# A change to a kernel

A Trainium2 kernel in raw Bass. Each change is traced through the code before it is run; then its result is given, and at the end why.

## The inputs

From the reference program:

~~~python
D_MODEL = 1024
BATCH = 1
SEQ = 256
DEPTH = 2
DEC_BATCH = 8
DEC_SEQ = 4
PAST_LEN = 2048
PAGE_SIZE = 128
CHUNK = 128
N_GROUPS_A = 8
D_A = 1024
GROUP_A = D_A // N_GROUPS_A
D_B = 1024
CONV_W = 3
D_PLE = 256
N_KEYS = 128
N_EXPERTS = N_KEYS * N_KEYS
PEER_HEADS = 8
D_QUERY = 256
D_HALF = D_QUERY // 2
TOPK = 16
PEER_BLOCK = 256
EPS = 1e-6
D_IN = 2 * D_A + 3 * D_B + 2 * D_MODEL
kernel_name = 'hybrid_gmlp_shortconv_peer_decoder_step'
_drawn_inputs = setup_inputs
def setup_inputs(seed: int = 0) -> dict:
    key = jax.random.key(seed)
    ks = jax.random.split(key, 32)
    f32 = jnp.float32
    nrm = lambda k, s, sc: (jax.random.normal(k, s, f32) * sc).astype(f32)
    gain = lambda k, s: 1.0 + 0.02 * jax.random.normal(k, s, f32)
    return {
        'x_prompt': nrm(ks[0], (BATCH, SEQ, D_MODEL), 1.0),
        'x_sample': nrm(ks[1], (DEC_BATCH, DEC_SEQ, D_MODEL), 1.0),
        'state_conv': nrm(ks[2], (DEPTH, DEC_BATCH, CONV_W - 1, D_B), 1.0),
        'p_prompt': nrm(ks[3], (DEPTH, BATCH, SEQ, D_PLE), 1.0),
        'p_sample': nrm(ks[4], (DEPTH, DEC_BATCH, DEC_SEQ, D_PLE), 1.0),
        'ln1': gain(ks[5], (DEPTH, D_MODEL)),
        'w_in': nrm(ks[6], (DEPTH, D_MODEL, D_IN), D_MODEL ** -0.5),
        'ln_v': gain(ks[7], (DEPTH, D_A)),
        'w_s': nrm(ks[8], (DEPTH, N_GROUPS_A, CHUNK, CHUNK), CHUNK ** -0.5),
        'b_s': gain(ks[9], (DEPTH, N_GROUPS_A, CHUNK)),
        'conv_w': nrm(ks[10], (DEPTH, CONV_W, D_B), CONV_W ** -0.5),
        'w_a': nrm(ks[11], (DEPTH, D_A, D_MODEL), D_A ** -0.5),
        'w_b': nrm(ks[12], (DEPTH, D_B, D_MODEL), D_B ** -0.5),
        'w_o': nrm(ks[13], (DEPTH, D_MODEL, D_MODEL), D_MODEL ** -0.5),
        'ln2': gain(ks[14], (DEPTH, D_MODEL)),
        'w_q': nrm(ks[15], (DEPTH, D_MODEL, PEER_HEADS * D_QUERY), D_MODEL ** -0.5),
        'k1': nrm(ks[16], (DEPTH, N_KEYS, D_HALF), D_HALF ** -0.5),
        'k2': nrm(ks[17], (DEPTH, N_KEYS, D_HALF), D_HALF ** -0.5),
        'u_tab': nrm(ks[18], (DEPTH, N_EXPERTS, D_MODEL), D_MODEL ** -0.5),
        'v_tab': nrm(ks[19], (DEPTH, N_EXPERTS, D_MODEL), PEER_HEADS ** -0.5),
        'ln3': gain(ks[20], (DEPTH, D_MODEL)),
        'w_pg': nrm(ks[21], (DEPTH, D_MODEL, D_MODEL), D_MODEL ** -0.5),
        'w_ple': nrm(ks[22], (DEPTH, D_PLE, D_MODEL), D_PLE ** -0.5),
        'ln_f': gain(ks[23], (D_MODEL,)),
    }
def setup_inputs(seed=0):
    import zlib
    import numpy as np
    out = dict(_drawn_inputs(seed))
    spreads = {}
    factors = {'ln3': 19.532, 'ln_f': 8.435}
    for name, (base, spread) in spreads.items():
        noise = np.random.default_rng([zlib.crc32(name.encode()), seed]).standard_normal(out[name].shape)
        drawn = base * np.exp(spread * noise) if base else spread * noise
        out[name] = __import__('jax').numpy.asarray(drawn.astype(out[name].dtype))
    for name, factor in factors.items():
        out[name] = (out[name] * factor).astype(out[name].dtype)
    return out
~~~

## The kernel

This version passes the check below. Parts that the changes do not touch are left out, as marked.

~~~python
import concourse.bass as bass
from concourse import mybir
from contextlib import ExitStack
P = 128
DEPTH = 2
D = 1024
C = D // P
SEQ, DEC_B, DEC_S = 256, 8, 4
DEC = DEC_B * DEC_S
T = SEQ + DEC
CHUNK = 128
GROUPS = 8
HEADS = 8
KEYS = 128
TOPK = 16
D_PLE = 256
CP = D_PLE // P
EPS = 1e-6
TT = 96
NT = T // TT
ROUTES = NT * HEADS
EXT = 2 + SEQ + DEC_B * (2 + DEC_S)
SEGS = ["v", "u", "c", "x", "b", "ga", "gb"]
Q_IN = 0
Q_A = 14
Q_B = 16
Q_O = 18
Q_Q = 20
Q_U = 24
Q_V = Q_U + KEYS // 4
Q_PG = Q_V + KEYS // 4
Q_PLE = Q_PG + 2
QUADS = Q_PLE + 1
UNITS = 4 * QUADS
U_TOP = 12
U_ONLY = 2
U_MIX = KEYS // 4 - U_TOP - U_ONLY
E_MIX = 4 * (U_TOP + U_ONLY)
EVACS = UNITS - KEYS
NORMS = 4
PREPS = 7
F32 = mybir.dt.float32
F32R = mybir.dt.float32r
U32 = mybir.dt.uint32
ALU = mybir.AluOpType
ACT = mybir.ActivationFunctionType
AX = mybir.AxisListType
LOWEST = -3.0e38
def hybrid_trunk(nc, stream, x_in, pe_in, conv_in, gains_in, ws_in, ws_blk_in, bias_in, keys_in,
                 y_out, conv_out, v_out):
    ctx = ExitStack()
    with ctx:
        def sb(name, shape, dt, where=ctx):
            return where.enter_context(nc.sbuf_tensor(name, shape, dt))
        def sem(name):
            return ctx.enter_context(nc.semaphore(name))
        raw = sb("raw", [P, 4, D], F32)
        w_hi = sb("w_hi", [P, 2, D], F32R)
        w_lo = sb("w_lo", [P, 2, D], F32R)
        h_hi = sb("h_hi", [P, C, T], F32R)
        h_lo = sb("h_lo", [P, C, T], F32R)
        gains = sb("gains", [P, DEPTH, 8, C], F32)
        iota = sb("iota", [P, P], F32)
        ident = sb("ident", [P, P], F32)
        ones = sb("ones", [P, P], F32)
        eps = sb("eps", [P, 1], F32)
        routeT = sb("routeT", [P, 3, T], F32)
        hot1 = sb("hot1", [P, 4, P], F32)
        hot2 = sb("hot2", [P, 4, P], F32)
        act_u = sb("act_u", [P, 2, T], F32)
# ... lines 71 to 84 left out
        after = sb("after", [P, C, 2 + 2 * DEC_B], F32, mixer)
        mixer.close()
        routing = ExitStack()
        scores = sb("scores", [TT, ROUTES, 2, KEYS], F32, routing)
        row = sb("row", [TT, 2, KEYS], F32, routing)
        top = sb("top", [TT, TOPK], F32, routing)
        cut = sb("cut", [TT, 2, KEYS], F32, routing)
        cand = sb("cand", [TT, TOPK, TOPK], F32, routing)
        cand2 = sb("cand2", [TT, TOPK, TOPK], F32, routing)
        hit = sb("hit", [TT, 2, TOPK, TOPK], F32, routing)
        best = sb("best", [TT, 2, TOPK], F32, routing)
        besti = sb("besti", [TT, 2, TOPK], U32, routing)
        bestf = sb("bestf", [TT, 2, TOPK], F32, routing)
        pick = sb("pick", [TT, TOPK], U32, routing)
        pick2 = sb("pick2", [TT, 2, TOPK], U32, routing)
        pickf = sb("pickf", [TT, 2, TOPK], F32, routing)
        route = sb("route", [TT, 3, ROUTES, TOPK], F32, routing)
        total = sb("total", [TT, ROUTES], F32, routing)
        keys = sb("keys", [P, 2, KEYS], F32, routing)
        routing.close()
        front.close()
        mat = sb("mat", [P, KEYS, T], F32)
        sq = ext[:, :, 0:T]
        ps = ctx.enter_context(nc.psum_tensor("ps", [P, 8, 512], F32))
        x_keep = nc.dram_tensor("x_keep", (P, C * T), F32, kind="Internal").ap()
        raw_in = [sem(f"raw_in{j}") for j in range(4)]
        hi = sem("hi")
        lo = sem("lo")
        mm = sem("mm")
        evac = sem("evac")
        passed = sem("passed")
# ... lines 116 to 134 left out
        mix_ok = sem("mix_ok")
# ... lines 136 to 140 left out
        s_used = sem("s_used")
# ... lines 142 to 146 left out
        ex_ok = sem("ex_ok")
        rt_w = sem("rt_w")
        rT_ok = sem("rT_ok")
        rT_in = sem("rT_in")
        one_ok = sem("one_ok")
        hot_ok = sem("hot_ok")
        g_ok = sem("g_ok")
        g_used = sem("g_used")
        au_used = sem("au_used")
        m_hi = sem("m_hi")
        m_lo = sem("m_lo")
        block = ctx.enter_context(nc.Block())
        def flat(ap):
            return ap.rearrange("p a b -> p (a b)")
        def sample(ap):
            return ap.rearrange("p c (b s) -> p c b s", b=DEC_B)
        def unit_ap(tensor, k):
            return tensor[:, bass.ds(k, 1), :].rearrange("p o n -> p (o n)")
        @block.sync
        def _(sp):
            quads = stream.rearrange("(q j) p n -> j q p n", j=4)
            for j in range(4):
                sp.dma_start(raw[:, j, :], quads[j, 0]).then_inc(raw_in[j], 16)
            with sp.Fori(1, DEPTH * QUADS) as q:
                free = [sp.snap(q * 4 + (j - 3)) for j in range(4)]
                for j in range(4):
                    src = quads[j][bass.ds(q, 1)].rearrange("o p n -> (o p) n")
                    sp.wait_ge(lo, free[j])
                    sp.dma_start(raw[:, j, :], src).then_inc(raw_in[j], 16)
        @block.gpsimd
        def _(pool):
            pool.dma_start(gains[:, :, :, :], gains_in).then_inc(gains_got, 16)
            pool.dma_start(x[:, :, :], x_in).then_inc(x_got, 16)
            pool.iota(iota[:, :], [[1, P]], base=0, channel_multiplier=0,
                      allow_small_or_imprecise_dtypes=True).then_inc(const_pool, 1)
            pool.wait_ge(const_dve, 3)
            pool.affine_select(ident[:, :], ident[:, :], [[-1, P]], ALU.is_equal, 0.0, base=0,
                               channel_multiplier=1).then_inc(const_pool, 1)
            with pool.Fori(0, DEPTH) as L:
# ... lines 186 to 189 left out
                pool.dma_start(ws[:, :, :], ws_in[bass.ds(L, 1)].rearrange("o p g t -> (o p) g t")
                               ).then_inc(mixw_got, 16)
                pool.dma_start(bias[:, :, :], bias_in[bass.ds(L, 1)]).then_inc(mixw_got, 16)
                pool.dma_start(prev[:, :, :, :].rearrange("p c b s -> p (c b s)"),
                               conv_in[bass.ds(L, 1)].rearrange("o p c b s -> (o p) (c b s)")
# ... lines 195 to 211 left out
                pool.sem_inc(passed, 1)
                pool.dma_start(conv_out[bass.ds(L, 1)].rearrange("o p c s -> (o p) (c s)"),
                               flat(after[:, :, :])).then_inc(out_c, 16)
                pool.wait_ge(s_used, L * GROUPS + GROUPS)
                pool.sem_inc(passed, 1)
                pool.dma_start(keys[:, :, :], keys_in[bass.ds(L, 1)].rearrange("o p h k -> (o p) h k")
                               ).then_inc(keys_got, 16)
                pool.wait_ge(x_new, L * 3 + 2)
                pool.sem_inc(passed, 1)
                pool.dma_start(x_keep, flat(x[:, :, :])).then_inc(kept, 16)
                pool.wait_ge(rT_in, L + 1)
                pool.sem_inc(passed, 1)
                pool.memset(mat[:, E_MIX:KEYS, :], 1.0).then_inc(one_ok, 1)
                pool.wait_ge(m_lo, L * KEYS + KEYS)
                pool.sem_inc(passed, 1)
                pool.dma_start(flat(x[:, :, :]), x_keep).then_inc(back, 16)
                pool.dma_start(z[:, 0:CP, :], pe_in[bass.ds(L, 1)].rearrange("o p c t -> (o p) c t")
                               ).then_inc(pe_got, 16)
# ... lines 230 to 236 left out
        def _(act):
            for _ in range(4):
                act.nop().then_inc(evac, 1)
            act.wait_ge(const_dve, 3)
            act.wait_ge(x_got, 16)
            with act.Fori(0, DEPTH) as L:
                q0 = act.snap(L * QUADS)
                u0 = act.snap(L * UNITS)
                def split(q, j):
                    act.wait_ge(raw_in[j], (q0 + q) * 16 + 16)
                    act.activation(w_hi[:, j % 2, :], raw[:, j, :], ACT.Copy).then_inc(hi, 1)
                def step(q, j, last=False):
                    act.wait_ge(mm, u0 + q * 4 + (j + 1))
                    if not last:
                        split(q + (j + 2) // 4, (j + 2) % 4)
                def segment(q_first, quads, evacuate):
                    with act.Fori(0, quads) as i:
                        for j in range(4):
                            step(i + q_first, j)
                            evacuate(i, j).then_inc(evac, 1)
                def squares(n, src):
                    act.activation(sq, src, ACT.Square).then_inc(sq_ok, 1)
                def mean_root(n):
                    act.wait_ge(ss_ok, L * NORMS + n)
                    act.activation(root[:, :], ps[:, 4, 0:T], ACT.Sqrt, bias=eps[:, 0:1],
                                   scale=1.0 / D).then_inc(rt_ok, 1)
                def upper(dst, src):
                    act.activation(dst, src, ACT.Copy).then_inc(op_hi, 1)
                def to_z(first, func):
                    def evacuate(i, j):
                        return act.activation(unit_ap(z, i * 4 + (first + j)), ps[:, j, 0:T], func)
                    return evacuate
# ... lines 269 to 296 left out
                segment(Q_B, 2, to_z(16, ACT.Copy))
                act.wait_ge(mix_ok, L + 1)
                upper(h_hi[:, :, :], t_op[:, :, :])
                segment(Q_O, 2, to_z(24, ACT.Copy))
# ... lines 301 to 307 left out
                for g in range(ROUTES // 2):
                    act.wait_ge(sc_ok, L * (ROUTES // 2) + (g + 1))
                    act.activation(scores[:, 2 * g:2 * g + 2, :, :].rearrange("p a b k -> p (a b k)"),
                                   ps[0:TT, 4 + g % 4, :], ACT.Copy).then_inc(sc_in, 1)
                def to_mat(i, j):
                    return act.activation(unit_ap(mat, i * 4 + j), ps[:, j, 0:T], ACT.Gelu_apprx_tanh)
                act.wait_ge(kept, L * 16 + 16)
                segment(Q_U, U_TOP, to_mat)
                act.wait_ge(top_ok, L + 1)
                act.activation(route[:, 2, :, :].rearrange("p r k -> p (r k)"),
                               route[:, 2, :, :].rearrange("p r k -> p (r k)"), ACT.Exp).then_inc(ex_ok, 1)
                def to_mat2(i, j):
                    return act.activation(unit_ap(mat, i * 4 + (4 * U_TOP + j)), ps[:, j, 0:T],
                                          ACT.Gelu_apprx_tanh)
                segment(Q_U + U_TOP, U_ONLY, to_mat2)
                with act.Fori(0, U_MIX) as i:
                    for j in range(4):
                        step(i + (Q_U + U_TOP + U_ONLY), j)
                        act.wait_ge(au_used, L * (4 * U_MIX) + i * 4 + (j + 1))
                        act.activation(act_u[:, j % 2, :], ps[:, j, 0:T], ACT.Gelu_apprx_tanh).then_inc(evac, 1)
                def mat_upper(e, j):
                    act.activation(h_hi[:, j, :], unit_ap(mat, e), ACT.Copy).then_inc(m_hi, 1)
                act.wait_ge(au_used, L * (4 * U_MIX) + (4 * U_MIX + 2))
                act.wait_ge(g_used, L * (T // 4) + (T // 4 + 2))
                mat_upper(0, 0)
                mat_upper(1, 1)
                with act.Fori(0, KEYS // 4 - 1) as i:
# ... lines 335 to 349 left out
                for j in range(4):
                    step(Q_PLE, j, last=(j >= 2))
                    for k in range(2):
                        a = act.activation(z[:, 16 + 2 * j + k, :], ps[:, (2 * j + k) % 4, 0:T], ACT.Copy)
                    a.then_inc(evac, 1)
            act.wait_ge(x_new, DEPTH * 3 + 1)
            act.activation(sq, x[:, :, :], ACT.Square).then_inc(sq_ok, 1)
            act.wait_ge(ss_ok, DEPTH * NORMS + 1)
            act.activation(root[:, :], ps[:, 4, 0:T], ACT.Sqrt, bias=eps[:, 0:1], scale=1.0 / D).then_inc(rt_ok, 1)
        @block.vector
        def _(dve):
            dve.memset(ones[:, :], 1.0).then_inc(const_dve, 1)
            dve.memset(ident[:, :], 1.0).then_inc(const_dve, 1)
            dve.memset(eps[:, :], EPS).then_inc(const_dve, 1)
            for _ in range(2):
# ... lines 365 to 370 left out
            def norm(gain_of, n, src):
                dve.wait_ge(rt_ok, n)
                dve.reciprocal(root[:, :], root[:, :])
                dve.drain()
                for c in range(C):
                    t = dve.scalar_tensor_tensor(out=t_op[:, c, :], in0=src[:, c, :], scalar=gain_of(c),
                                                 in1=root[:, :], op0=ALU.mult, op1=ALU.mult)
                t.then_inc(nt_ok, 1)
                dve.drain()
            with dve.Fori(0, DEPTH) as L:
                u0 = dve.snap(L * UNITS)
                def split(q, j):
                    dve.wait_ge(hi, u0 + q * 4 + (j + 1))
                    dve.tensor_tensor(w_lo[:, j % 2, :], raw[:, j, :], w_hi[:, j % 2, :].bitcast(F32),
                                      ALU.subtract).then_inc(lo, 1)
                def ahead(q, j):
                    split(q + (j + 2) // 4, (j + 2) % 4)
                def segment(q_first, quads):
                    dve.sem_inc(passed, 1)
                    with dve.Fori(0, quads) as i:
                        for j in range(4):
                            ahead(i + q_first, j)
                def gain(kind):
                    return lambda c: gains[:, bass.ds(L, 1), kind, c:c + 1].rearrange("p o c -> p (o c)")
                def evacuated(quads):
                    dve.wait_ge(evac, L * EVACS + (4 + 4 * quads))
                def lower(n, dst, src, upper_half):
                    dve.wait_ge(op_hi, L * PREPS + n)
                    dve.tensor_tensor(dst, src, upper_half.bitcast(F32), ALU.subtract).then_inc(op_lo, 1)
# ... lines 400 to 425 left out
                N = EXT - 2
# ... lines 427 to 438 left out
                dve.tensor_tensor(sample(z[:, 32:40, SEQ:T]), sample(z[:, 32:40, SEQ:T]),
                                  sample(tap[:, :, 2 + SEQ:EXT])[:, :, :, 0:DEC_S], ALU.mult).then_inc(ab_ok, 1)
                dve.drain()
                segment(11, 3)
# ... lines 443 to 451 left out
                dve.wait_ge(out_v, L * 16 + 16)
                dve.tensor_tensor(t_op[:, :, :], z[:, 0:8, :], z[:, 16:24, :], ALU.add).then_inc(mix_ok, 1)
                lower(4, h_lo[:, :, :], t_op[:, :, :], h_hi[:, :, :])
                segment(Q_O, 2)
                evacuated(Q_O + 2)
                dve.tensor_tensor(x[:, :, :], x[:, :, :], z[:, 24:32, :], ALU.add).then_inc(x_new, 1)
                dve.drain()
                norm(gain(2), L * NORMS + 3, x)
                lower(5, h_lo[:, :, :], t_op[:, :, :], h_hi[:, :, :])
                segment(Q_Q, 4)
                def top16(dst, idx, src, spare):
                    dve.max(dst[:, 0:8], src)
                    dve.drain()
                    dve.max_index(idx[:, 0:8], dst[:, 0:8], src)
                    dve.match_replace(spare, dst[:, 0:8], src, LOWEST)
                    dve.drain()
                    dve.max(dst[:, 8:16], spare)
                    dve.drain()
                    dve.max_index(idx[:, 8:16], dst[:, 8:16], spare)
                def choose(r):
                    dve.tensor_copy(row[:, :, :], scores[:, bass.ds(r, 1), :, :].rearrange("p o h k -> p (o h) k"))
                    dve.drain()
                    for half in range(2):
                        top16(best[:, half, :], besti[:, half, :], row[:, half, :], cut[:, half, :])
                    dve.drain()
                    dve.tensor_copy(bestf[:, :, :], besti[:, :, :])
                    dve.tensor_tensor(cand[:, :, :], best[:, 0, :].unsqueeze(2).to_broadcast([TT, TOPK, TOPK]),
                                      best[:, 1, :].unsqueeze(1).to_broadcast([TT, TOPK, TOPK]), ALU.add)
                    dve.drain()
                    top16(top[:, :], pick[:, :], flat(cand[:, :, :]), flat(cand2[:, :, :]))
                    dve.drain()
                    dve.tensor_scalar(pick2[:, 0, :], pick[:, :], 4, None, ALU.logical_shift_right)
                    dve.tensor_scalar(pick2[:, 1, :], pick[:, :], 15, None, ALU.bitwise_and)
                    dve.drain()
                    dve.tensor_copy(pickf[:, :, :], pick2[:, :, :])
                    dve.drain()
                    for half in range(2):
                        dve.tensor_tensor(hit[:, half, :, :],
                                          pickf[:, half, :].unsqueeze(2).to_broadcast([TT, TOPK, TOPK]),
                                          iota[0:TT, 0:TOPK].unsqueeze(1).to_broadcast([TT, TOPK, TOPK]), ALU.is_equal)
                    dve.drain()
                    for half in range(2):
                        dve.tensor_tensor(hit[:, half, :, :], hit[:, half, :, :],
                                          bestf[:, half, :].unsqueeze(1).to_broadcast([TT, TOPK, TOPK]), ALU.mult)
                    dve.drain()
                    dve.tensor_reduce(route[:, 0:2, bass.ds(r, 1), :].rearrange("p h o k -> p h (o k)"),
                                      hit[:, :, :, :], AX.X, ALU.add)
                    dve.tensor_scalar(route[:, 2, bass.ds(r, 1), :].rearrange("p o k -> p (o k)"), top[:, :],
                                      top[:, 0:1], None, ALU.subtract)
                dve.wait_ge(sc_in, L * (ROUTES // 2) + ROUTES // 2)
                dve.sem_inc(passed, 1)
                with dve.Fori(0, U_TOP) as i:
                    for j in range(4):
                        ahead(i + Q_U, j)
                        if j % 2 == 1:
                            choose(i * 2 + j // 2)
                dve.drain().then_inc(top_ok, 1)
                segment(Q_U + U_TOP, 1)
                dve.wait_ge(ex_ok, L + 1)
                dve.tensor_reduce(total[:, :], route[:, 2, :, :], AX.X, ALU.add)
                dve.drain()
                dve.reciprocal(total[:, :], total[:, :])
                dve.drain()
                dve.tensor_tensor(route[:, 2, :, :], route[:, 2, :, :],
                                  total[:, :].unsqueeze(2).to_broadcast([TT, ROUTES, TOPK]), ALU.mult)
                dve.drain().then_inc(rt_w, 1)
                segment(Q_U + U_TOP + 1, U_ONLY - 1)
                dve.wait_ge(rT_ok, L + 1)
                for k in range(3):
                    dve.tensor_copy(routeT[:, k, :], ps[:, 4 + k, 0:T])
                dve.drain().then_inc(rT_in, 1)
                def one_hots(g):
                    for k in range(4):
                        def col(a):
                            return routeT[:, a, bass.ds(g * 4 + k, 1)]
                        dve.tensor_scalar(hot1[:, k, :], iota[:, :], col(0), col(2), ALU.is_equal, ALU.mult)
                        dve.tensor_scalar(hot2[:, k, :], iota[:, :], col(1), None, ALU.is_equal)
                    dve.drain().then_inc(hot_ok, 1)
                dve.wait_ge(one_ok, L + 1)
                dve.sem_inc(passed, 1)
                with dve.Fori(0, U_MIX) as i:
                    for j in range(4):
                        g = i * 4 + j
                        one_hots(g)
                        ahead(i + (Q_U + U_TOP + U_ONLY), j)
                        dve.wait_ge(evac, L * EVACS + g + (4 * (Q_U + U_TOP + U_ONLY) + 5))
                        tile = unit_ap(mat, i * 4 + (E_MIX + j))
                        dve.tensor_tensor(tile, tile, act_u[:, j % 2, :], ALU.mult).then_inc(au_used, 1)
                        dve.drain()
                        dve.wait_ge(g_ok, L * (T // 4) + g + 1)
                        part = mat[:, :, bass.ds(g * 4, 4)]
                        dve.tensor_tensor(part, part, ps[:, 4 + j % 2, :].rearrange("p (k e) -> p e k", k=4),
                                          ALU.mult).then_inc(g_used, 1)
                        dve.drain()
                def mat_lower(e, j):
                    dve.wait_ge(m_hi, L * KEYS + e + 1)
                    dve.tensor_tensor(h_lo[:, j, :], unit_ap(mat, e), h_hi[:, j, :].bitcast(F32),
                                      ALU.subtract).then_inc(m_lo, 1)
                mat_lower(0, 0)
                mat_lower(1, 1)
                with dve.Fori(0, KEYS // 4 - 1) as i:
                    for j in range(4):
                        ahead(i + Q_V, j)
                        mat_lower(i * 4 + (j + 2), (j + 2) % 4)
                for j in range(4):
                    ahead(Q_PG - 1, j)
                    if j < 2:
                        mat_lower(KEYS - 2 + j, j + 2)
                dve.wait_ge(mm, u0 + 4 * Q_PG)
                dve.wait_ge(back, L * 16 + 16)
                for c in range(C):
# ... lines 563 to 572 left out
                dve.drain()
                dve.tensor_tensor(x[:, :, :], x[:, :, :], z[:, 16:24, :], ALU.add).then_inc(x_new, 1)
                dve.drain()
            norm(lambda c: gains[:, 0, 7, c:c + 1], DEPTH * NORMS + 1, x)
        @block.tensor
        def _(pe):
            pe.wait_ge(const_dve, 3)
            pe.wait_ge(const_pool, 2)
            def sum_squares(n):
                pe.wait_ge(sq_ok, n)
                for c in range(C):
                    m = pe.matmul(ps[:, 4, 0:T], ones[:, :], sq[:, c, :], start=(c == 0), stop=(c == C - 1))
                m.then_inc(ss_ok, 1)
            with pe.Fori(0, DEPTH) as L:
                u0 = pe.snap(L * UNITS)
                e0 = pe.snap(L * EVACS)
                def product(out, w, j, col, rhs_hi, rhs_lo, first, last):
                    wh = w_hi[:, j % 2, col:col + P]
                    wl = w_lo[:, j % 2, col:col + P]
                    pe.matmul(out, wh, rhs_hi, start=first, stop=False)
                    pe.matmul(out, wh, rhs_lo, start=False, stop=False)
                    return pe.matmul(out, wl, rhs_hi, start=False, stop=last)
                def unit(q, j, evac_q, a_hi, a_lo):
                    pe.wait_ge(lo, u0 + q * 4 + (j + 1))
                    pe.wait_ge(evac, e0 + evac_q * 4 + (j + 1))
                    for c in range(C):
                        m = product(ps[:, j, 0:T], None, j, c * P, a_hi[:, c, :], a_lo[:, c, :], c == 0, c == C - 1)
                    m.then_inc(mm, 1)
                def segment(q_first, quads, a_hi=h_hi, a_lo=h_lo, skipped=0):
                    pe.sem_inc(passed, 1)
                    with pe.Fori(0, quads) as i:
                        for j in range(4):
                            unit(i + q_first, j, i + (q_first - skipped), a_hi, a_lo)
                def operand(n):
                    pe.wait_ge(op_lo, L * PREPS + n)
# ... lines 608 to 624 left out
                for g in range(GROUPS):
                    if g >= 4:
                        pe.wait_ge(s_used, L * GROUPS + (g - 3))
                    out = ps[:, 4 + g % 4, 0:T]
                    pe.matmul(out, ones[0:1, :], bias[0:1, g, :], start=True, stop=False)
# ... lines 630 to 632 left out
                    pe.matmul(out[:, SEQ:T], v_tok[0:DEC, 2, g * P:g * P + P], ws_blk[:, g, :],
                              start=False, stop=True).then_inc(s_ok, 1)
                segment(8, 6)
                operand(2)
# ... lines 637 to 644 left out
                pe.wait_ge(keys_got, L * 16 + 16)
                pe.wait_ge(evac, e0 + (4 + 4 * (Q_Q + 4)))
                for r in range(ROUTES):
                    g, tile, head = r // 2, r // HEADS, r % HEADS
                    if r % 2 == 0 and g >= 4:
                        pe.wait_ge(sc_in, L * (ROUTES // 2) + (g - 3))
                    for half in range(2):
                        at = r % 2 * 2 * KEYS + half * KEYS
# ... lines 653 to 659 left out
                for k in range(3):
                    for tile in range(NT):
                        m = pe.transpose(ps[:, 4 + k, tile * TT:tile * TT + TT],
                                         route[:, k, tile * HEADS:tile * HEADS + HEADS, :].rearrange(
                                             "p r k -> p (r k)"), ident[0:TT, 0:TT])
                m.then_inc(rT_ok, 1)
                with pe.Fori(0, U_MIX) as i:
                    for j in range(4):
                        q = i + (Q_U + U_TOP + U_ONLY)
                        unit(q, j, q, h_hi, h_lo)
                        pe.wait_ge(hot_ok, L * (T // 4) + i * 4 + (j + 1))
                        pe.wait_ge(g_used, L * (T // 4) + i * 4 + (j + 1))
                        for k in range(4):
                            m = pe.matmul(ps[:, 4 + j % 2, k * P:k * P + P], hot2[:, k, :], hot1[:, k, :],
                                          start=True, stop=True)
                        m.then_inc(g_ok, 1)
                def expert_unit(q, j, e, first=False, last=False):
                    pe.wait_ge(lo, u0 + q * 4 + (j + 1))
                    pe.wait_ge(m_lo, L * KEYS + e + 1)
                    for c in range(C):
                        m = product(ps[:, c, 0:T], None, j, c * P, h_hi[:, j, :], h_lo[:, j, :], first, last)
                    m.then_inc(mm, 1)
                for j in range(4):
                    expert_unit(Q_V, j, j, first=(j == 0))
# ... lines 684 to 692 left out
                for j in range(4):
                    pe.wait_ge(lo, u0 + (4 * Q_PLE + j + 1))
                    pe.wait_ge(evac, e0 + (4 * (Q_PLE - KEYS // 4) + j + 3))
                    for k in range(2):
                        for c in range(CP):
                            m = product(ps[:, (2 * j + k) % 4, 0:T], None, j, (k * CP + c) * P,
                                        b_hi[:, c, :], b_lo[:, c, :], c == 0, c == CP - 1)
                    m.then_inc(mm, 1)
            sum_squares(DEPTH * NORMS + 1)
def kernel(x_prompt, x_sample, state_conv, p_prompt, p_sample, ln1, w_in, ln_v, w_s, b_s, conv_w, w_a, w_b,
# ... lines 703 to 706 left out
    def lay(a):
        return np.ascontiguousarray(np.asarray(a))
    def tiles(w):
        w = np.asarray(w)
        k, n = w.shape
        return w.reshape(k // P, P, n // P, P).transpose(2, 1, 0, 3).reshape(n // P, P, k)
# ... lines 713 to 732 left out
    def tokens(prompt, sample):
        f = prompt.shape[-1]
        a = np.concatenate([np.asarray(prompt).reshape(SEQ, f), np.asarray(sample).reshape(DEC, f)])
        return lay(a.T.reshape(f // P, P, T).transpose(1, 0, 2))
    def per_feature(a):
        return np.asarray(a).reshape(C, P).T
# ... lines 739 to 745 left out
    keys = np.stack([np.asarray(k1).transpose(0, 2, 1), np.asarray(k2).transpose(0, 2, 1)], axis=2)
# ... lines 747 to 759 left out
    ins = [nc.dram_tensor(n, a.shape, F32, kind="ExternalInput").ap() for n, a in arrays.items()]
    shapes = {"y_out": (P, C, T), "conv_out": (DEPTH, P, C, 2 + 2 * DEC_B),
              "v_out": (DEPTH, P, C, DEC)}
    outs = [nc.dram_tensor(n, sh, F32, kind="ExternalOutput").ap() for n, sh in shapes.items()]
# ... lines 764 to 766 left out
    after = got["conv_out"]
# ... lines 768 to 772 left out
~~~

## The check

Each version is built for the chip and then run in the instruction-level simulator with its race detector on. The run must end, and the outputs must be finite and agree with the reference within bounds. A version can fail by a data race, a semaphore race, a deadlock, NaN or inf, wrong values, a read of memory that it has not written, or a refusal by the build. The simulator fills memory that was never written with NaN and refuses most reads of bytes that still belong to an earlier tile. The race detector takes semaphore waits and drains, with what follows from them, as order. Queue order serves between TensorE's matmuls and transposes, except in the row-tile case below; on another engine it does not order a compute instruction's write after an earlier compute instruction's read, whatever the distance. It also counts as data races, when nothing orders them, two engines on one PSUM bank and 32-partition quadrant, reads included; two matmuls from different row tiles of one tiling mode into one bank and quadrant; and two Pool instructions in which different Q7 cores both read or both write the same 16 partitions, the cores being counted from each operand's start partition. A wait on an engine's compute instruction covers its earlier compute instructions. Most reads of SBUF or PSUM bytes last written under another tensor's name are refused, padding included.

## Change 1, to the kernel above

~~~diff
--- before.py
+++ after.py
@@ -32,9 +32,12 @@
 Q_PLE = Q_PG + 2
 QUADS = Q_PLE + 1
 UNITS = 4 * QUADS
-U_TOP = 12
-U_ONLY = 2
-U_MIX = KEYS // 4 - U_TOP - U_ONLY
+U_MIX = 12
+GROUP = 4
+N_GROUPS = T // GROUP
+PER_QUAD = N_GROUPS // U_MIX
+U_ONLY = 3
+U_TOP = KEYS // 4 - U_ONLY - U_MIX
 E_MIX = 4 * (U_TOP + U_ONLY)
 EVACS = UNITS - KEYS
 NORMS = 4
@@ -86,25 +89,25 @@
         mixer.close()
         routing = ExitStack()
         scores = sb("scores", [TT, ROUTES, 2, KEYS], F32, routing)
-        row = sb("row", [TT, 2, KEYS], F32, routing)
-        top = sb("top", [TT, TOPK], F32, routing)
-        cut = sb("cut", [TT, 2, KEYS], F32, routing)
-        cand = sb("cand", [TT, TOPK, TOPK], F32, routing)
-        cand2 = sb("cand2", [TT, TOPK, TOPK], F32, routing)
-        hit = sb("hit", [TT, 2, TOPK, TOPK], F32, routing)
-        best = sb("best", [TT, 2, TOPK], F32, routing)
-        besti = sb("besti", [TT, 2, TOPK], U32, routing)
-        bestf = sb("bestf", [TT, 2, TOPK], F32, routing)
-        pick = sb("pick", [TT, TOPK], U32, routing)
-        pick2 = sb("pick2", [TT, 2, TOPK], U32, routing)
-        pickf = sb("pickf", [TT, 2, TOPK], F32, routing)
+        row = sb("row", [TT, 4, KEYS], F32, routing)
+        best = sb("best", [TT, 4, TOPK], F32, routing)
+        besti = sb("besti", [TT, 4, TOPK], U32, routing)
+        bestf = sb("bestf", [TT, 4, TOPK], F32, routing)
+        hit = sb("hit", [TT, 4, TOPK, TOPK], F32, routing)
+        top = sb("top", [TT, 2, TOPK], F32, routing)
+        pick = sb("pick", [TT, 2, TOPK], U32, routing)
+        pick2 = sb("pick2", [TT, 4, TOPK], U32, routing)
+        pickf = sb("pickf", [TT, 4, TOPK], F32, routing)
         route = sb("route", [TT, 3, ROUTES, TOPK], F32, routing)
         total = sb("total", [TT, ROUTES], F32, routing)
-        keys = sb("keys", [P, 2, KEYS], F32, routing)
         routing.close()
         front.close()
         mat = sb("mat", [P, KEYS, T], F32)
         sq = ext[:, :, 0:T]
+        keys = z[:, 5 * C, 0:2 * KEYS].rearrange("p (h k) -> p h k", h=2)
+        cut = hit[:, 0:2, :, :].rearrange("p r (h a) b -> p (r h) (a b)", h=2)
+        cand = hit[:, 2:4, :, :]
+        cand2 = row[:, :, :].rearrange("p (r h) (a b) -> p r (h a) b", r=2, b=TOPK)
         ps = ctx.enter_context(nc.psum_tensor("ps", [P, 8, 512], F32))
         x_keep = nc.dram_tensor("x_keep", (P, C * T), F32, kind="Internal").ap()
         raw_in = [sem(f"raw_in{j}") for j in range(4)]
@@ -148,7 +151,6 @@
         rt_w = sem("rt_w")
         rT_ok = sem("rT_ok")
         rT_in = sem("rT_in")
-        one_ok = sem("one_ok")
         hot_ok = sem("hot_ok")
         g_ok = sem("g_ok")
         g_used = sem("g_used")
@@ -212,16 +214,20 @@
                 pool.sem_inc(passed, 1)
                 pool.dma_start(conv_out[bass.ds(L, 1)].rearrange("o p c s -> (o p) (c s)"),
                                flat(after[:, :, :])).then_inc(out_c, 16)
-                pool.wait_ge(s_used, L * GROUPS + GROUPS)
+                pool.wait_ge(mix_ok, L + 1)
                 pool.sem_inc(passed, 1)
                 pool.dma_start(keys[:, :, :], keys_in[bass.ds(L, 1)].rearrange("o p h k -> (o p) h k")
                                ).then_inc(keys_got, 16)
                 pool.wait_ge(x_new, L * 3 + 2)
                 pool.sem_inc(passed, 1)
                 pool.dma_start(x_keep, flat(x[:, :, :])).then_inc(kept, 16)
-                pool.wait_ge(rT_in, L + 1)
-                pool.sem_inc(passed, 1)
-                pool.memset(mat[:, E_MIX:KEYS, :], 1.0).then_inc(one_ok, 1)
+                with pool.Fori(Q_U, Q_V) as q:
+                    for j in range(4):
+                        n = q * 4 + (j + 2)
+                        pool.wait_ge(hi, L * UNITS + n + 1)
+                        pool.sem_inc(passed, 1)
+                        pool.tensor_tensor(w_lo[:, j % 2, :], raw[:, (j + 2) % 4, :],
+                                           w_hi[:, j % 2, :].bitcast(F32), ALU.subtract).then_inc(lo, 1)
                 pool.wait_ge(m_lo, L * KEYS + KEYS)
                 pool.sem_inc(passed, 1)
                 pool.dma_start(flat(x[:, :, :]), x_keep).then_inc(back, 16)
@@ -314,8 +320,7 @@
                 act.wait_ge(kept, L * 16 + 16)
                 segment(Q_U, U_TOP, to_mat)
                 act.wait_ge(top_ok, L + 1)
-                act.activation(route[:, 2, :, :].rearrange("p r k -> p (r k)"),
-                               route[:, 2, :, :].rearrange("p r k -> p (r k)"), ACT.Exp).then_inc(ex_ok, 1)
+                act.activation(route[:, 2, :, :], route[:, 2, :, :], ACT.Exp).then_inc(ex_ok, 1)
                 def to_mat2(i, j):
                     return act.activation(unit_ap(mat, i * 4 + (4 * U_TOP + j)), ps[:, j, 0:T],
                                           ACT.Gelu_apprx_tanh)
@@ -328,7 +333,7 @@
                 def mat_upper(e, j):
                     act.activation(h_hi[:, j, :], unit_ap(mat, e), ACT.Copy).then_inc(m_hi, 1)
                 act.wait_ge(au_used, L * (4 * U_MIX) + (4 * U_MIX + 2))
-                act.wait_ge(g_used, L * (T // 4) + (T // 4 + 2))
+                act.wait_ge(g_used, L * N_GROUPS + (N_GROUPS + 2))
                 mat_upper(0, 0)
                 mat_upper(1, 1)
                 with act.Fori(0, KEYS // 4 - 1) as i:
@@ -459,54 +464,60 @@
                 norm(gain(2), L * NORMS + 3, x)
                 lower(5, h_lo[:, :, :], t_op[:, :, :], h_hi[:, :, :])
                 segment(Q_Q, 4)
-                def top16(dst, idx, src, spare):
-                    dve.max(dst[:, 0:8], src)
-                    dve.drain()
-                    dve.max_index(idx[:, 0:8], dst[:, 0:8], src)
-                    dve.match_replace(spare, dst[:, 0:8], src, LOWEST)
-                    dve.drain()
-                    dve.max(dst[:, 8:16], spare)
-                    dve.drain()
-                    dve.max_index(idx[:, 8:16], dst[:, 8:16], spare)
-                def choose(r):
-                    dve.tensor_copy(row[:, :, :], scores[:, bass.ds(r, 1), :, :].rearrange("p o h k -> p (o h) k"))
-                    dve.drain()
-                    for half in range(2):
-                        top16(best[:, half, :], besti[:, half, :], row[:, half, :], cut[:, half, :])
-                    dve.drain()
+                def top16(pairs):
+                    for dst, idx, src, spare in pairs:
+                        dve.max(dst[:, 0:8], src)
+                    dve.drain()
+                    for dst, idx, src, spare in pairs:
+                        dve.match_replace(spare, dst[:, 0:8], src, LOWEST)
+                        dve.max_index(idx[:, 0:8], dst[:, 0:8], src)
+                    dve.drain()
+                    for dst, idx, src, spare in pairs:
+                        dve.max(dst[:, 8:16], spare)
+                    dve.drain()
+                    for dst, idx, src, spare in pairs:
+                        dve.max_index(idx[:, 8:16], dst[:, 8:16], spare)
+                    dve.drain()
+                def choose(pair):
+                    grid = [TT, 2, TOPK, TOPK]
+                    dve.tensor_copy(row[:, :, :].rearrange("p h k -> p (h k)"),
+                                    scores[:, bass.ds(pair * 2, 2), :, :].rearrange("p r h k -> p (r h k)"))
+                    dve.drain()
+                    top16([(best[:, h, :], besti[:, h, :], row[:, h, :], cut[:, h, :]) for h in range(4)])
                     dve.tensor_copy(bestf[:, :, :], besti[:, :, :])
-                    dve.tensor_tensor(cand[:, :, :], best[:, 0, :].unsqueeze(2).to_broadcast([TT, TOPK, TOPK]),
-                                      best[:, 1, :].unsqueeze(1).to_broadcast([TT, TOPK, TOPK]), ALU.add)
-                    dve.drain()
-                    top16(top[:, :], pick[:, :], flat(cand[:, :, :]), flat(cand2[:, :, :]))
-                    dve.drain()
-                    dve.tensor_scalar(pick2[:, 0, :], pick[:, :], 4, None, ALU.logical_shift_right)
-                    dve.tensor_scalar(pick2[:, 1, :], pick[:, :], 15, None, ALU.bitwise_and)
+                    by_route = best[:, :, :].rearrange("p (r h) k -> p r h k", h=2)
+                    dve.tensor_tensor(cand[:, :, :, :], by_route[:, :, 0, :].unsqueeze(3).to_broadcast(grid),
+                                      by_route[:, :, 1, :].unsqueeze(2).to_broadcast(grid), ALU.add)
+                    dve.drain()
+                    top16([(top[:, r, :], pick[:, r, :], flat(cand[:, r, :, :]), flat(cand2[:, r, :, :]))
+                           for r in range(2)])
+                    ranks = pick2[:, :, :].rearrange("p (r h) k -> p r h k", h=2)
+                    dve.tensor_scalar(ranks[:, :, 0, :], pick[:, :, :], 4, None, ALU.logical_shift_right)
+                    dve.tensor_scalar(ranks[:, :, 1, :], pick[:, :, :], 15, None, ALU.bitwise_and)
                     dve.drain()
                     dve.tensor_copy(pickf[:, :, :], pick2[:, :, :])
-                    dve.drain()
-                    for half in range(2):
-                        dve.tensor_tensor(hit[:, half, :, :],
-                                          pickf[:, half, :].unsqueeze(2).to_broadcast([TT, TOPK, TOPK]),
-                                          iota[0:TT, 0:TOPK].unsqueeze(1).to_broadcast([TT, TOPK, TOPK]), ALU.is_equal)
-                    dve.drain()
-                    for half in range(2):
-                        dve.tensor_tensor(hit[:, half, :, :], hit[:, half, :, :],
-                                          bestf[:, half, :].unsqueeze(1).to_broadcast([TT, TOPK, TOPK]), ALU.mult)
-                    dve.drain()
-                    dve.tensor_reduce(route[:, 0:2, bass.ds(r, 1), :].rearrange("p h o k -> p h (o k)"),
-                                      hit[:, :, :, :], AX.X, ALU.add)
-                    dve.tensor_scalar(route[:, 2, bass.ds(r, 1), :].rearrange("p o k -> p (o k)"), top[:, :],
-                                      top[:, 0:1], None, ALU.subtract)
+                    for r in range(2):
+                        dve.tensor_scalar(route[:, 2, bass.ds(pair * 2 + r, 1), :].rearrange("p o k -> p (o k)"),
+                                          top[:, r, :], top[:, r, 0:1], None, ALU.subtract)
+                    dve.drain()
+                    grid = [TT, 4, TOPK, TOPK]
+                    dve.tensor_tensor(hit[:, :, :, :], pickf[:, :, :].unsqueeze(3).to_broadcast(grid),
+                                      iota[0:TT, 0:TOPK].unsqueeze(1).unsqueeze(1).to_broadcast(grid),
+                                      ALU.is_equal)
+                    dve.drain()
+                    dve.tensor_tensor(hit[:, :, :, :], hit[:, :, :, :],
+                                      bestf[:, :, :].unsqueeze(2).to_broadcast(grid), ALU.mult)
+                    dve.drain()
+                    for r in range(2):
+                        dve.tensor_reduce(route[:, 0:2, bass.ds(pair * 2 + r, 1), :].rearrange(
+                            "p h o k -> p h (o k)"), hit[:, 2 * r:2 * r + 2, :, :], AX.X, ALU.add)
                 dve.wait_ge(sc_in, L * (ROUTES // 2) + ROUTES // 2)
                 dve.sem_inc(passed, 1)
-                with dve.Fori(0, U_TOP) as i:
-                    for j in range(4):
-                        ahead(i + Q_U, j)
-                        if j % 2 == 1:
-                            choose(i * 2 + j // 2)
+                with dve.Fori(0, ROUTES // 2) as pair:
+                    choose(pair)
                 dve.drain().then_inc(top_ok, 1)
-                segment(Q_U + U_TOP, 1)
+                before = KEYS - -(-4 * (3 * TOPK + 1) * ROUTES // (4 * T)) - 1
+                dve.memset(mat[:, E_MIX:before, :], 1.0)
                 dve.wait_ge(ex_ok, L + 1)
                 dve.tensor_reduce(total[:, :], route[:, 2, :, :], AX.X, ALU.add)
                 dve.drain()
@@ -515,34 +526,44 @@
                 dve.tensor_tensor(route[:, 2, :, :], route[:, 2, :, :],
                                   total[:, :].unsqueeze(2).to_broadcast([TT, ROUTES, TOPK]), ALU.mult)
                 dve.drain().then_inc(rt_w, 1)
-                segment(Q_U + U_TOP + 1, U_ONLY - 1)
                 dve.wait_ge(rT_ok, L + 1)
                 for k in range(3):
                     dve.tensor_copy(routeT[:, k, :], ps[:, 4 + k, 0:T])
                 dve.drain().then_inc(rT_in, 1)
                 def one_hots(g):
-                    for k in range(4):
-                        def col(a):
-                            return routeT[:, a, bass.ds(g * 4 + k, 1)]
-                        dve.tensor_scalar(hot1[:, k, :], iota[:, :], col(0), col(2), ALU.is_equal, ALU.mult)
-                        dve.tensor_scalar(hot2[:, k, :], iota[:, :], col(1), None, ALU.is_equal)
-                    dve.drain().then_inc(hot_ok, 1)
-                dve.wait_ge(one_ok, L + 1)
-                dve.sem_inc(passed, 1)
-                with dve.Fori(0, U_MIX) as i:
-                    for j in range(4):
-                        g = i * 4 + j
-                        one_hots(g)
-                        ahead(i + (Q_U + U_TOP + U_ONLY), j)
-                        dve.wait_ge(evac, L * EVACS + g + (4 * (Q_U + U_TOP + U_ONLY) + 5))
-                        tile = unit_ap(mat, i * 4 + (E_MIX + j))
-                        dve.tensor_tensor(tile, tile, act_u[:, j % 2, :], ALU.mult).then_inc(au_used, 1)
-                        dve.drain()
-                        dve.wait_ge(g_ok, L * (T // 4) + g + 1)
-                        part = mat[:, :, bass.ds(g * 4, 4)]
-                        dve.tensor_tensor(part, part, ps[:, 4 + j % 2, :].rearrange("p (k e) -> p e k", k=4),
+                    for k in range(GROUP):
+                        dve.tensor_scalar(hot1[:, k, :], iota[:, :], routeT[:, 0, bass.ds(g * GROUP + k, 1)],
+                                          routeT[:, 2, bass.ds(g * GROUP + k, 1)], ALU.is_equal, ALU.mult)
+                    grid = [P, GROUP, P]
+                    dve.tensor_tensor(hot2[:, :, :], iota[:, :].unsqueeze(1).to_broadcast(grid),
+                                      routeT[:, 1, bass.ds(g * GROUP, GROUP)].unsqueeze(2).to_broadcast(grid),
+                                      ALU.is_equal).then_inc(hot_ok, 1)
+                def spread(i, last=False):
+                    tile_after = {1: 0, 3: 1, 4: 2, 5: 3}
+                    tiles = 0
+                    for k in range(PER_QUAD):
+                        g = i * PER_QUAD + k
+                        dve.wait_ge(g_ok, L * N_GROUPS + g + 1)
+                        if not (last and k == PER_QUAD - 1):
+                            one_hots(g + 1)
+                        dve.wait_ge(au_used, L * (4 * U_MIX) + i * 4 + (tiles + 2))
+                        part = mat[:, :, bass.ds(g * GROUP, GROUP)]
+                        dve.tensor_tensor(part, part, ps[:, 4 + k % 2, :].rearrange("p (k e) -> p e k", k=GROUP),
                                           ALU.mult).then_inc(g_used, 1)
-                        dve.drain()
+                        if k in tile_after:
+                            j = tile_after[k]
+                            dve.wait_ge(evac, L * EVACS + i * 4 + (4 * (Q_U + U_TOP + U_ONLY) + 5 + j))
+                            dve.wait_ge(g_used, L * N_GROUPS + g + 3)
+                            tile = unit_ap(mat, i * 4 + (E_MIX + j))
+                            dve.tensor_tensor(tile, tile, act_u[:, j % 2, :], ALU.mult).then_inc(au_used, 1)
+                            tiles += 1
+                dve.memset(mat[:, before:KEYS, :], 1.0)
+                one_hots(0)
+                dve.drain()
+                with dve.Fori(0, U_MIX - 1) as i:
+                    spread(i)
+                spread(U_MIX - 1, last=True)
+                dve.drain()
                 def mat_lower(e, j):
                     dve.wait_ge(m_hi, L * KEYS + e + 1)
                     dve.tensor_tensor(h_lo[:, j, :], unit_ap(mat, e), h_hi[:, j, :].bitcast(F32),
@@ -586,7 +607,7 @@
             with pe.Fori(0, DEPTH) as L:
                 u0 = pe.snap(L * UNITS)
                 e0 = pe.snap(L * EVACS)
-                def product(out, w, j, col, rhs_hi, rhs_lo, first, last):
+                def product(out, j, col, rhs_hi, rhs_lo, first, last):
                     wh = w_hi[:, j % 2, col:col + P]
                     wl = w_lo[:, j % 2, col:col + P]
                     pe.matmul(out, wh, rhs_hi, start=first, stop=False)
@@ -596,7 +617,7 @@
                     pe.wait_ge(lo, u0 + q * 4 + (j + 1))
                     pe.wait_ge(evac, e0 + evac_q * 4 + (j + 1))
                     for c in range(C):
-                        m = product(ps[:, j, 0:T], None, j, c * P, a_hi[:, c, :], a_lo[:, c, :], c == 0, c == C - 1)
+                        m = product(ps[:, j, 0:T], j, c * P, a_hi[:, c, :], a_lo[:, c, :], c == 0, c == C - 1)
                     m.then_inc(mm, 1)
                 def segment(q_first, quads, a_hi=h_hi, a_lo=h_lo, skipped=0):
                     pe.sem_inc(passed, 1)
@@ -660,24 +681,33 @@
                 for k in range(3):
                     for tile in range(NT):
                         m = pe.transpose(ps[:, 4 + k, tile * TT:tile * TT + TT],
-                                         route[:, k, tile * HEADS:tile * HEADS + HEADS, :].rearrange(
-                                             "p r k -> p (r k)"), ident[0:TT, 0:TT])
+                                         route[:, k, tile * HEADS:tile * HEADS + HEADS, :].rearrange("p r k -> p (r k)"),
+                                         ident[0:TT, 0:TT])
                 m.then_inc(rT_ok, 1)
                 with pe.Fori(0, U_MIX) as i:
+                    groups_at = [5, 10, 16, 21, 26, 31]
+                    done, k = 0, 0
                     for j in range(4):
-                        q = i + (Q_U + U_TOP + U_ONLY)
-                        unit(q, j, q, h_hi, h_lo)
-                        pe.wait_ge(hot_ok, L * (T // 4) + i * 4 + (j + 1))
-                        pe.wait_ge(g_used, L * (T // 4) + i * 4 + (j + 1))
-                        for k in range(4):
-                            m = pe.matmul(ps[:, 4 + j % 2, k * P:k * P + P], hot2[:, k, :], hot1[:, k, :],
-                                          start=True, stop=True)
-                        m.then_inc(g_ok, 1)
+                        pe.wait_ge(lo, u0 + i * 4 + (4 * (Q_U + U_TOP + U_ONLY) + j + 1))
+                        pe.wait_ge(evac, e0 + i * 4 + (4 * (Q_U + U_TOP + U_ONLY) + j + 1))
+                        for c in range(C):
+                            m = product(ps[:, j, 0:T], j, c * P, h_hi[:, c, :], h_lo[:, c, :], c == 0, c == C - 1)
+                            if c == C - 1:
+                                m.then_inc(mm, 1)
+                            done += 1
+                            if done in groups_at:
+                                pe.wait_ge(hot_ok, L * N_GROUPS + i * PER_QUAD + (k + 1))
+                                pe.wait_ge(g_used, L * N_GROUPS + i * PER_QUAD + (k + 1))
+                                for t in range(GROUP):
+                                    m = pe.matmul(ps[:, 4 + k % 2, t * P:t * P + P], hot2[:, t, :], hot1[:, t, :],
+                                                  start=True, stop=True)
+                                m.then_inc(g_ok, 1)
+                                k += 1
                 def expert_unit(q, j, e, first=False, last=False):
                     pe.wait_ge(lo, u0 + q * 4 + (j + 1))
                     pe.wait_ge(m_lo, L * KEYS + e + 1)
                     for c in range(C):
-                        m = product(ps[:, c, 0:T], None, j, c * P, h_hi[:, j, :], h_lo[:, j, :], first, last)
+                        m = product(ps[:, c, 0:T], j, c * P, h_hi[:, j, :], h_lo[:, j, :], first, last)
                     m.then_inc(mm, 1)
                 for j in range(4):
                     expert_unit(Q_V, j, j, first=(j == 0))
@@ -695,7 +725,7 @@
                     pe.wait_ge(evac, e0 + (4 * (Q_PLE - KEYS // 4) + j + 3))
                     for k in range(2):
                         for c in range(CP):
-                            m = product(ps[:, (2 * j + k) % 4, 0:T], None, j, (k * CP + c) * P,
+                            m = product(ps[:, (2 * j + k) % 4, 0:T], j, (k * CP + c) * P,
                                         b_hi[:, c, :], b_lo[:, c, :], c == 0, c == CP - 1)
                     m.then_inc(mm, 1)
             sum_squares(DEPTH * NORMS + 1)
~~~

### Trace

1. Hunks, in order.
- Constants: T=288, U_MIX=12, GROUP=4, N_GROUPS=72, PER_QUAD=6, U_ONLY=3, U_TOP=17, E_MIX=80.
- Routing buffers doubled for pairs; `cut` and `cand` view `hit`, `cand2` views `row`, `keys` views `z[:, 40, 0:256]`.
- `one_ok` removed with the Pool memset and its wait.
- Pool: `keys` load waits on `mix_ok`; a new loop does `w_lo` subtractions and increments `lo`.
- ACT: Exp operand shape, `g_used` threshold.
- DVE: `top16`/`choose` by pairs, memsets of `mat`, `spread`; its splits for the U quads are gone.
- PE: `product` loses an unused argument; one-hot matmuls interleave with the U units in banks 4 and 5.

2. Pair selection. ROUTES=24, so 12 trips. `row` is 4×128, and `cand2` is the same 512 floats as 2×16×16. `hit` is 4×256: `cut` takes the first 512, `cand` the last 512. Does an alias get overwritten while read? `top16` now ends with `dve.drain()`, so `max_index` on `cut` is complete before `hit` is rebuilt, and `max_index` on `cand2` before the next trip. The final `tensor_reduce` reads `hit` without a drain after it, but the next trip copies `row` and drains before `match_replace` writes `cut`. `row` itself was last read, as `cand2`, before a drain. Each `top`, `pickf` and `bestf` rewrite also has drains in between. Closed.

3. `keys` in `z`. The DMA writes it under the name of `z` and PE waits `keys_got`. `mix_ok` comes after the mixer sum; Q_O writes `z[:, 24:32]`, not column 40. The allocation of `z` and some uses of columns 40 and up are left out (partly left out: kernel), so the size and earlier readers are not settled by printed lines.

4. `mat` over routing. `before` = 128 − ceil(4704/1152) − 1 = 128−5−1 = 122. The first memset covers units 80 to 121 after the choose drain; 122 to 127 wait until `rT_ok` is met and `routeT` copied. 4704 bytes is `route` (4608) plus `total` (96), the last two routing buffers. ACT writes units 0 to 67 (78336 bytes) while `scores` is still read; whether this stays below `scores` depends on addresses set in left-out lines.

5. `spread`. `g_used` and `au_used` appear to be seeded with 2 (the consumers' thresholds agree; the seeding loop is partly left out). Group g raises `g_used` to g+3; the tile following it waits `g + 3`, so row and column products are ordered. The next part waits `au_used` at i*4+tiles+2, which covers the preceding tile. `one_hots(g+1)` waits `g_ok` ≥ g+1, so PE has read the hot buffers; one set suffices. First trip: g=0, bank 4; g=1, bank 5. PE's write of bank 4 for g=2 waits `g_used` ≥ 3, which is part 0 done. Last: i=11, k=5, g=71, no further one-hot. Counts are 72 for `hot_ok`, 72 for `g_used`, 48 for `au_used`, matching every layer stride.

6. Can that part stall? PE issues groups after 5, 10, 16, 21, 26 and 31 products. Tile 0 goes after k=1, when unit 0 (8 products) is done; tile 3 after k=5, and PE needs nothing from DVE to finish product 32. ACT evacuates unit 3 once `au_used` shows tile 1 consumed. No cycle.

7. Pool as an engine for the split. It touches SBUF only, on all 128 partitions from 0, so each core keeps its own rows. The `w_lo` slot was read by PE for unit n−2; `hi` for n follows ACT's wait on `mm` ≥ n−1, so the slot is free. Index range: q from Q_U=24 to Q_V−1=55, n from 98 to 225. DVE's last split before is `ahead(Q_Q+3, 3)`, n=97; its first after is `ahead(Q_V, 0)`, n=226. No unit is missed or doubled.

8. Is `lo`, now raised by two engines, still a count that names its unit? Formerly DVE alone raised it, and one engine's increments came in unit order. Take L=0. DVE raises it for unit 97, so PE expects `lo` ≥ 98 to mean unit 97 is split. Pool's first is unit 98, meant to be value 99.
Pool's gate: `pool.wait_ge(hi, L * UNITS + n + 1)`, `hi` ≥ 99. ACT raises that in `step(Q_U, 0)` after `mm` ≥ 97, that is, unit 96 done by PE. Unit 96 required `lo` ≥ 97, which is DVE's split of unit 96 only.
DVE's split of 97 waits `hi` ≥ 98, raised one ACT split earlier. Nothing in Pool's chain includes the completion of that DVE instruction. Its raw and `w_hi` slots are number 1, Pool's are raw slot 2 and `w_hi` slot 0, so data flow does not join them either.

9. Could another wait order them? Pool's `x_new` wait is met by the DVE add before the Q_Q segment, hence before the split of 97. `kept` is Pool's own DMA. SP's load for unit 98 waits `lo` ≥ 95. ACT's score copies wait on PE's `sc_ok`; PE needs `sc_in` from ACT and `evac` from ACT. DVE's next signal after split 97 is `top_ok`, which ACT waits on only after all 17 U_TOP quads. The printed lines supply no edge.

10. Consequence by numbers. With `lo`=97, PE finishes unit 96 and waits for 98. If DVE's subtraction for 97 is late, ACT does split 98, Pool subtracts and raises `lo` to 98. PE's wait passes and it reads `w_lo[:, 1, :]` without DVE's write being guaranteed. In the usual timing DVE finishes long before, during the scores, but that is schedule, not order. The Trainium skill's architecture page says engines run in parallel and synchronize only through semaphores, so time spent in the score stage supplies no order.

11. The return handover has the same shape. Pool splits 225 behind `hi` ≥ 226; DVE splits 226 behind `hi` ≥ 227, which by the two-ahead scheme needs unit 224 done, thus `lo` ≥ 225, not 226. DVE's intervening `mat_lower` waits come from ACT's `mat_upper`, which follows the `au_used` and `g_used` ends, not Pool's split 225. So `lo` ≥ 226 can be met by DVE's increment in place of Pool's. Some ACT lines there are left out; the first handover does not depend on them.

12. Weighing. Pair aliases, one-hot pacing and the unit ranges close; the placement of `mat` and `z` rests partly on unseen lines. The shared `lo` does not close: a PE wait can be met by either DVE's or Pool's increment at the first Q_U handover in layer 0. This should be met before the other engine change matters. It would also leave the `w_lo` read unordered, so a data-race report is the alternative; the primary defect is the ambiguous semaphore count. The forecast is a semaphore race.

Verdict before the run: it fails with a semaphore race (chance of passing: 21 in 100).

### Result

The version failed with a semaphore race.

~~~text
SemaphoreRace: Pool (I-196) increments semaphore 105:lo from 98 to 99 and is not ordered after SP (I-6028)'s wait for it >= 98, which can be met by DVE (I-2690) (incremented it to 98) and also by this update: on hardware the wait may pass after either.
~~~

## Trying a fix

Step 8: DVE I-2690 splits unit 97, raising `lo` to 98; Pool I-196 splits 98. SP I-6028 is the load of unit 101. Pool must first wait for 98, and DVE for Pool's 226, step 11's handover. Separately, part 0 lacks a wait for `mat` units 78 and 79.

~~~diff
--- before.py
+++ after.py
@@ -222,4 +222,6 @@
                 pool.sem_inc(passed, 1)
                 pool.dma_start(x_keep, flat(x[:, :, :])).then_inc(kept, 16)
+                pool.wait_ge(lo, L * UNITS + (4 * Q_U + 2))
+                pool.sem_inc(passed, 1)
                 with pool.Fori(Q_U, Q_V) as q:
                     for j in range(4):
@@ -559,4 +561,5 @@
                             tiles += 1
                 dve.memset(mat[:, before:KEYS, :], 1.0)
+                evacuated(Q_U + U_TOP + U_ONLY)
                 one_hots(0)
                 dve.drain()
@@ -571,4 +574,6 @@
                 mat_lower(0, 0)
                 mat_lower(1, 1)
+                dve.wait_ge(lo, u0 + (4 * Q_V + 2))
+                dve.sem_inc(passed, 1)
                 with dve.Fori(0, KEYS // 4 - 1) as i:
                     for j in range(4):
~~~

Each engine's first increment now follows the other's last, at 98 and 226 per layer. Neither wait cycles: splits 97 and 225 need only `hi`. `evacuated(44)` waits for `evac` 180, so ACT's `mat` writes precede part 0, whose PE gates reach only unit 77; those evacuations need nothing later from DVE. The main remaining risk is the early DVE memset or `keys` in `z`, whose layout rests on left-out lines. Chance of passing: 77 in 100.

The patched version passed the check.

The pass confirms that the patched lines leave nothing that the check reports; the patched version was not run on a chip. Hunks 1 and 3 cure both handovers of `lo` and keep Pool's split. Hunk 2 closes a read of `mat` that no run reported, and no run tested it or hunk 3 alone. DVE gives up starting `one_hots(0)` while ACT still evacuates the last `U_ONLY` units. The forecast's layout risk, named as resting on left-out lines, did not show.

## Why change 1 failed

The check's rule decides: an increment that a wait did not count, and that is large enough to meet it in a counted one's place, is safe only when ordered after that wait, or after the increments that it counted. In the kernel before change 1, DVE alone raised `lo`, in unit order, which supplied the second kind of order.

Hunk 2 answers to the data-race rule: ACT's writes of `mat` have to be ordered before DVE's part 0 reads and writes the same bytes. Before the change, `dve.wait_ge(evac, ...)` stood ahead of every part.

A chip could be harmed (not run): if Pool came first, SP could overwrite `raw` while DVE still reads it, and PE could read an unfinished `w_lo[:, 1, :]`. At this first handover DVE's split of 97 would have to be later than ACT's score copies, which come before ACT's split of 98.

The trace in hindsight. The verdict before the run was right. Steps 8 to 10 decided it. They follow PE's wait, while the message names SP's wait, which guards `raw` reuse.

Step 6's "PE needs nothing from DVE to finish product 32" holds only once group 5, issued after product 31, has passed its waits on `hot_ok` and `g_used`, both raised by DVE. When DVE waits at tile 3 that is past, so the pacing does not stall.

Step 5 left an access untested: part 0 reads all 128 units of `mat`. Behind `g_ok`, PE's `evac` wait of 177 covers stream units up to 172, and its `lo` wait of 177, through Pool's `hi` wait and ACT's order, covers 173. Nothing covers 174 and 175, which are `mat` units 78 and 79. In layer 0 the patched version waits for `evac` >= 180, which covers them.

Step 11's return handover is the same fault at a second place, and the patched version orders it too. Steps 3 and 4 rested on left-out lines; the patched version passed with those placements unchanged, so the check found no fault in them.

To carry over. When part of a counted series of increments moves to a second engine, take every waiter on that count at each handover, buffer reuse by DMA included, and check that an increment which the wait does not count is ordered after the wait or after the increments which it counts. Ordering the new producer's first increment after the old one's last, as here, is one way to get this. When a wait moves later in a loop, check again what each access now ahead of it reads and writes.
